# A change to a kernel

A Trainium2 kernel in Tile. Each change is traced through the code before it is run; then its result is given, and at the end why.

## The inputs

From the reference program:

~~~python
D_MODEL = 1024
BATCH = 1
SEQ = 512
DEPTH = 2
CTX_LEN = 256
GRID_W = 64
A_WIDTH = 512
A_GROUPS = 4
CHUNK = 128
B_HEADS = 8
B_QK_DIM = 64
B_V_DIM = 2 * B_QK_DIM
B_WIDTH = B_HEADS * B_V_DIM
QK_COLS = 2 * B_HEADS * B_QK_DIM
Q_BLOCK = 128
ROPE_THETA = 10000.0
C_WIDTH = 512
CONV_W = 3
N_BRANCH = 3
D_FF = 2816
EPS = 1e-6
A_U = 0
A_V = A_U + A_WIDTH
B_Q = A_V + A_WIDTH
B_K = B_Q + QK_COLS
B_V = B_K + QK_COLS
C_IN = B_V + B_WIDTH
GATE = C_IN + 3 * C_WIDTH
IN_COLS = GATE + N_BRANCH * D_MODEL
kernel_name = 'hybrid_sgu_diffattn_shortconv_dit'
_drawn_inputs = setup_inputs
def setup_inputs(seed: int = 0) -> dict:
    key = jax.random.key(seed)
    ks = jax.random.split(key, 32)
    D = D_MODEL
    def nrm(k, shape, scale):
        return jax.random.normal(k, shape, jnp.float32) * scale
    return {
        'x': nrm(ks[0], (BATCH, SEQ, D), 1.0),
        'c': nrm(ks[1], (BATCH, D), 1.0),
        'ctx': nrm(ks[2], (BATCH, CTX_LEN, D), 1.0),
        'c_ctx': nrm(ks[3], (D,), 1.0),
        'ada_w': nrm(ks[4], (DEPTH, D, 6 * D), 0.5 * D ** -0.5),
        'ada_b': nrm(ks[5], (DEPTH, 6 * D), 0.02),
        'norm1_g': 1.0 + nrm(ks[6], (DEPTH, D), 0.02),
        'norm2_g': 1.0 + nrm(ks[7], (DEPTH, D), 0.02),
        'w_in': nrm(ks[8], (DEPTH, D, IN_COLS), D ** -0.5),
        'sgu_ln_g': 1.0 + nrm(ks[9], (DEPTH, A_WIDTH), 0.02),
        'sgu_w': nrm(ks[10], (DEPTH, A_GROUPS, CHUNK, CHUNK), CHUNK ** -0.5),
        'sgu_b': 1.0 + nrm(ks[11], (DEPTH, A_GROUPS, CHUNK), 0.02),
        'q_norm_g': 1.0 + nrm(ks[12], (DEPTH, B_QK_DIM), 0.02),
        'k_norm_g': 1.0 + nrm(ks[13], (DEPTH, B_QK_DIM), 0.02),
        'lam_q1': nrm(ks[14], (DEPTH, B_QK_DIM), 0.1),
        'lam_k1': nrm(ks[15], (DEPTH, B_QK_DIM), 0.1),
        'lam_q2': nrm(ks[16], (DEPTH, B_QK_DIM), 0.1),
        'lam_k2': nrm(ks[17], (DEPTH, B_QK_DIM), 0.1),
        'subln_g': 1.0 + nrm(ks[18], (DEPTH, B_V_DIM), 0.02),
        'conv_w': nrm(ks[19], (DEPTH, CONV_W, C_WIDTH), CONV_W ** -0.5),
        'w_br_a': nrm(ks[20], (DEPTH, A_WIDTH, D), A_WIDTH ** -0.5),
        'w_br_b': nrm(ks[21], (DEPTH, B_WIDTH, D), B_WIDTH ** -0.5),
        'w_br_c': nrm(ks[22], (DEPTH, C_WIDTH, D), C_WIDTH ** -0.5),
        'w_out': nrm(ks[23], (DEPTH, D, D), D ** -0.5),
        'ffn_up': nrm(ks[24], (DEPTH, D, 2 * D_FF), D ** -0.5),
        'ffn_conv_w': nrm(ks[25], (DEPTH, CONV_W, 2 * D_FF), CONV_W ** -0.5),
        'ffn_conv_b': nrm(ks[26], (DEPTH, 2 * D_FF), 0.02),
        'ffn_down': nrm(ks[27], (DEPTH, D_FF, D), D_FF ** -0.5),
    }
def setup_inputs(seed=0):
    import zlib
    import numpy as np
    out = dict(_drawn_inputs(seed))
    spreads = {}
    factors = {'norm1_g': 4.613,
     'norm2_g': 17.838,
     'sgu_ln_g': 50.845,
     'sgu_b': 50.054,
     'q_norm_g': 32.15,
     'k_norm_g': 27.687,
     'lam_q1': 3.558,
     'lam_k1': 11.266,
     'lam_q2': 3.613,
     'lam_k2': 4.852,
     'subln_g': 200.0,
     'ffn_conv_b': 21.031}
    for name, (base, spread) in spreads.items():
        noise = np.random.default_rng([zlib.crc32(name.encode()), seed]).standard_normal(out[name].shape)
        drawn = base * np.exp(spread * noise) if base else spread * noise
        out[name] = __import__('jax').numpy.asarray(drawn.astype(out[name].dtype))
    for name, factor in factors.items():
        out[name] = (out[name] * factor).astype(out[name].dtype)
    return out
~~~

## The kernel

This version passes the check below. Parts that the changes do not touch are left out, as marked.

~~~python
import math
from contextlib import ExitStack
from itertools import islice
import numpy as np
import concourse.bass as bass
import concourse.tile as tile
from concourse import mybir
from concourse.masks import make_identity
F32 = mybir.dt.float32
F32R = mybir.dt.float32r
I32 = mybir.dt.int32
AF = mybir.ActivationFunctionType
ALU = mybir.AluOpType
AX = mybir.AxisListType
PSUM = bass.MemoryType.PSUM
DRAM = bass.MemoryType.DRAM
NL, NC, T, D = 512, 256, 768, 1024
NH, QD, VD = 8, 64, 128
FF = 2816
NFT = FF // 128
EPS = 1e-6
GROUPS = [(0, 8), (8, 16), (16, 22)]
C_U, C_VS, C_Q, C_K, C_V, C_C, C_G = 0, 512, 1024, 2048, 3072, 4096, 5632
PC_ADAB, PC_N1, PC_N2, PC_CW, PC_FW, PC_FB, PC_SUB, PC_LNG = 0, 48, 56, 64, 76, 208, 252, 253
# ... lines 25 to 33 stand in the diff
        act.sort(key=lambda e: e[1] / e[2])
        e = act[0]
        try:
            e[1] += next(e[0])
        except StopIteration:
            act.remove(e)
class Stream:
    def __init__(self, nc, dram, pool, rbufs, sbufs):
        self.nc, self.dram, self.pool = nc, dram, pool
        self.rbufs, self.sbufs = rbufs, sbufs
        self.lo_eng = nc.vector
        self.keys, self.loaded, self.split = [], 0, 0
        self.raw, self.hl = {}, {}
    def load_to(self, n):
        n = min(n, N_HALF)
        while self.loaded < n:
            i = self.loaded
            t = self.pool.tile([128, 1024], F32, tag="wraw", bufs=self.rbufs, name="wraw")
            self.nc.sync.dma_start(t, self.dram[i])
            self.raw[i] = t
            self.loaded += 1
    def split_to(self, n):
        n = min(n, N_HALF)
        while self.split < n:
            i = self.split
            self.load_to(i + 1)
            raw = self.raw.pop(i)
            hi = self.pool.tile([128, 1024], F32R, tag="whi", bufs=self.sbufs, name="whi")
            lo = self.pool.tile([128, 1024], F32R, tag="wlo", bufs=self.sbufs, name="wlo")
            self.nc.scalar.copy(hi, raw)
# ... lines 64 to 74 stand in the diff
        self.split_to(i)
        self.load_to(i + self.rbufs)
class Raw:
    def __init__(self, nc, dram, pool, bufs):
        self.nc, self.dram, self.pool, self.bufs, self.limit = nc, dram, pool, bufs, 0
        self.keys, self.loaded, self.raw = [], 0, {}
    def load_to(self, n):
        while self.loaded < min(n, self.limit):
            i = self.loaded
            t = self.pool.tile([128, 512], F32, tag="araw", bufs=self.bufs, name="araw")
            self.eng.dma_start(t, self.dram[i])
            self.raw[i] = t
            self.loaded += 1
    def start(self, pool, chunks, bufs, eng):
        self.eng = eng
        self.pool, self.bufs = pool, bufs
        self.limit = len(self.keys) + 8 * chunks
        self.load_to(len(self.keys) + min(bufs, 2))
    def take(self, *key):
        i = len(self.keys)
        self.keys.append(key)
        self.load_to(i + 1)
        return self.raw.pop(i)
# ... lines 98 to 104 stand in the diff
        t = pool.tile([128, n], F32, tag=tag + "t", bufs=1, name="rst")
        nv = pool.tile([128, n], F32, tag=tag + "n", bufs=1, name="rsn")
        self.rsqrt_in(y, v, t, nv)
        return y
    def rsqrt_in(self, y, v, t, nv):
        nc = self.nc
        nc.vector.tensor_scalar(y.bitcast(I32), v.bitcast(I32), 1, None, ALU.logical_shift_right)
        nc.vector.tensor_scalar(y.bitcast(I32), y.bitcast(I32), -1, 0x5F3759DF, ALU.mult, ALU.add)
        nc.vector.tensor_scalar(nv, v, -0.5, None, ALU.mult)
        for _ in range(3):
# ... lines 115 to 120 left out
    def gemm(self, w, ks, xs, segs, pss, c0=0, first=True, last=True):
        nc = self.nc
        hi, lo = w
        n = len(ks)
        for i, k in enumerate(ks):
            hh = hi[:, (c0 + k) * 128:(c0 + k + 1) * 128]
            hl = lo[:, (c0 + k) * 128:(c0 + k + 1) * 128]
            xh, xl = xs[k]
            st, sp = first and i == 0, last and i == n - 1
            for (o, m, _), ps in zip(segs, pss):
                nc.tensor.matmul(ps[:, :m], lhsT=hh, rhs=xh[:, o:o + m], start=st, stop=False)
                nc.tensor.matmul(ps[:, :m], lhsT=hh, rhs=xl[:, o:o + m], start=False, stop=False)
# ... lines 133 to 138 stand in the diff
        self.gemm(w, ks or list(range(8)), xs or self.h, segs, pss, c0)
        if ahead:
            self.ws.ahead()
            self.flush()
        return pss
    def flush(self):
# ... lines 145 to 269 stand in the diff
        nc.gpsimd.dma_start(rl[:, 0:RW_N], self.d["rows"][l:l + 1, :].to_broadcast([128, RW_N]))
        cs = self.slots.tile([128, T], F32, tag="A6", name="cs")[:, 0:512].rearrange("p (i b c) -> p i b c", i=2, b=4)
        nc.gpsimd.dma_start(cs, self.d["rope"])
        return rl, cs
    def attn_setup(self, l, pool, rl, cs):
        nc = self.nc
# ... lines 276 to 297 left out
    def qk_proj(self, l, h, pool, st):
# ... lines 299 to 308 left out
        for b in range(6 if l == 0 else 4):
            ps = self.mm.tile([128, 512], F32, tag="mm", name="mm")
            for k in range(8):
                hi, lo = (wa, wb)[k // 4]
                c = (k % 4) * 256
                hh, hl = self.h[k]
# ... lines 315 to 327 left out
            ps = self.mm.tile([128, 512], F32, tag="mm", name="mm")
# ... lines 329 to 341 left out
            pt = self.mm.tile([128, 512], F32, tag="mm", name="mmT")
# ... lines 343 to 379 left out
        ks = pool.tile([128, 4, 128], F32R, tag="ks", bufs=2, name="ks")
# ... lines 381 to 383 left out
    def qk_tr(self, l, h, pool, st):
# ... lines 385 to 389 left out
        for c in range(3):
            qs, ks = st.pop(("rope", c))
            t0 = c * 256
            for v in range(3):
                if v < 2 and c == 2 and l == 1:
                    continue
                pt = self.mm.tile([128, 512], F32R, tag="mm", name="mmT")
# ... lines 397 to 414 left out
        for o, m, _ in ((0, 512, 0), (512, 256, 1)):
            ps = self.mm.tile([128, 512], F32, tag="mm", name="mm")
# ... lines 417 to 425 left out
    def v_tr(self, l, h, pool, st):
# ... lines 427 to 431 left out
        for b0, nb in ((0, 4), (4, 2)):
            pt = self.mm.tile([128, 512], F32, tag="mm", name="mmT")
            for b in range(nb):
                nc.tensor.transpose(pt[:, b * 128:(b + 1) * 128], zv[:, (b0 + b) * 128:(b0 + b + 1) * 128], self.ident)
            pv = pt[:, :nb * 128].rearrange("p (b e) -> p b e", b=nb)
            nc.scalar.copy(vh[:, b0:b0 + nb, :], pv)
            nc.vector.tensor_tensor(vl[:, b0:b0 + nb, :], pv, vh[:, b0:b0 + nb, :].bitcast(F32), ALU.subtract)
            yield 430
    def c_fill(self, l, pool, scr):
        nc = self.nc
        segs = self.segs
# ... lines 443 to 448 stand in the diff
                for q in range(4):
                    self.gemm(w, [2 * q, 2 * q + 1], self.h, ((o, m, 0),), (ps,), first=(q == 0), last=(q == 3))
                    if q == 3:
                        if o == segs[-1][0]:
                            self.ws.ahead()
                        evac(o, m, ps)
                    yield 2.6 * m
        def mul(dst):
# ... lines 457 to 468 stand in the diff
        nc = self.nc
        mn = self.small.tile([128, 2], F32, tag="mn", bufs=2, name="mn")
        sm = self.small.tile([128, 2], F32, tag="sm", bufs=2, name="sm")
        p, ss = [], []
        for a in range(2):
# ... lines 474 to 484 left out
        for a in range(2):
            if nk > 256:
                nc.vector.tensor_reduce(mn[:, a:a + 1], ss[a], AX.X, ALU.min)
            if self.np % 3 < 2:
                pa = self.slots.tile([128, T], F32, tag=f"B{3 + 2 * (self.np % 3) + a}", name="pa")
            else:
                pa = pool.tile([128, T], F32, tag=f"p{a}", bufs=1, name="pa")
# ... lines 492 to 505 left out
    def to_at(self, st, a, nk, j, pool):
# ... lines 507 to 510 left out
        for b0 in range(0, nk // 128, 4):
            nb = min(4, nk // 128 - b0)
            pt = self.mm.tile([128, 512], F32, tag="mm", name="mmT")
            for b in range(nb):
                nc.tensor.transpose(pt[:, b * 128:(b + 1) * 128], a[:, (b0 + b) * 128:(b0 + b + 1) * 128], self.ident)
            pv = pt[:, :nb * 128].rearrange("p (b e) -> p b e", b=nb)
# ... lines 517 to 520 left out
    def av(self, st, kt0, nkt, yb, t0):
        nc = self.nc
        po = self.mm.tile([128, 512], F32, tag="mm", name="mmT")
# ... lines 524 to 529 left out
    def attn(self, l, h, pool, st):
        yb = self.slots.tile([128, T], F32, tag=f"A{h}", name="yb")
        self.yb[h] = yb
        seq = [(0, 0, T), (128, 0, T), (256, 0, T), (384, 0, T)]
        if l == 0:
            seq += [(512, 512, NC), (640, 512, NC)]
        n = len(seq)
        sc, am = {}, {}
        for i in range(n + 4):
            if i >= 4 and (i - 4) % 2:
                tt, kk, nn = seq[i - 4]
                self.av(st, kk // 128, nn // 128, yb, tt - 128)
                yield 1000
            if 0 <= i - 3 < n:
                self.to_at(st, am.pop(i - 3), seq[i - 3][2], (i - 3) % 2, pool)
                yield 700
            if i < n:
                sc[i] = self.scores(pool, st, *seq[i])
            if 0 <= i - 1 < n:
                am[i - 1] = self.combine(*sc.pop(i - 1))
            yield 1300
    def subln(self, l, pool):
        nc = self.nc
        segs = self.segs
        nb = sum(s[1] for s in segs) // 128
# ... lines 555 to 569 left out
        pss = [self.ad.tile([128, 512], F32, tag="ad", name="ssum") for _ in segs]
# ... lines 571 to 578 left out
        v, y, t, nv = [pool.tile([128, T], F32, tag="yk", name="srs") for _ in range(4)]
        for (o, m, _), ps in zip(segs, pss):
# ... lines 581 to 589 left out
                ps = self.mm.tile([128, 512], F32, tag="mm", name="mm")
# ... lines 591 to 595 left out
    def conv(self, dst, src, w, bias, segs, srcs=None):
        nc = self.nc
        for i, (o, m, _) in enumerate(segs):
            s = src[:, o:o + m] if srcs is None else srcs[i][:, :m]
            if bias is None:
                nc.scalar.activation(dst[:, o:o + m], s, AF.Identity, scale=w[1])
            else:
                nc.scalar.activation(dst[:, o:o + m], s, AF.Identity, scale=w[1], bias=bias)
            nc.vector.scalar_tensor_tensor(dst[:, o + 1:o + m], s[:, :m - 1], w[0], dst[:, o + 1:o + m],
                                           ALU.mult, ALU.add)
            nc.vector.scalar_tensor_tensor(dst[:, o:o + m - 1], s[:, 1:], w[2], dst[:, o:o + m - 1],
                                           ALU.mult, ALU.add)
# ... lines 608 to 625 left out
        segs = self.segs
        n = sum(s[1] for s in segs)
        nb = n // 128
        pc = self.pc[l]
# ... lines 630 to 654 left out
            pt = self.mm.tile([128, 512], F32, tag="mm", name="mm")
# ... lines 656 to 672 left out
                ps = self.mm.tile([128, 512], F32, tag="mm", name="mm")
# ... lines 674 to 691 left out
        for _ in lc:
# ... lines 693 to 698 left out
        for (o, m, _), ps in zip(self.segs, pg):
            nc.scalar.activation(s[:, o:o + m], ps[:, :m], AF.Sigmoid)
        return s
    def merge_ac(self, l, pool):
        nc = self.nc
        segs = self.segs
        n = sum(s[1] for s in segs)
        self.mp = []
        for j in range(8):
# ... lines 708 to 710 left out
            pa = self.fm(None, ks=[0, 1, 2, 3], xs=self.ya, w=w, c0=0)
# ... lines 712 to 716 left out
            sc = self.gate(l, 2, j, pool)
# ... lines 718 to 722 left out
    def merge_b(self, l, pool):
        nc = self.nc
        segs = self.segs
# ... lines 726 to 733 left out
        for j in range(8):
            sb = self.gate(l, 1, j, pool)
            yield 7800
            pb = self.fm(("wb", l, j), xs=ybs)
            for (o, m, _), ps in zip(segs, pb):
                nc.vector.tensor_tensor(sb[:, o:o + m], sb[:, o:o + m], ps[:, :m], ALU.mult)
            nc.gpsimd.tensor_tensor(sb[:, :n], sb[:, :n], self.mp[j][:, :n], ALU.add)
            mh = self.slots.tile([128, T], F32R, tag=f"A{j}", name="mh")
            ml = self.slots.tile([128, T], F32R, tag=f"B{j}", name="ml")
            self.split(mh[:, :n], ml[:, :n], sb[:, :n])
            self.m.append((mh, ml))
            yield 7800
    def residual(self, x, pss, g, j, segs):
# ... lines 747 to 760 stand in the diff
        pc = self.pc[l]
        for gi, (j0, j1) in enumerate(GROUPS):
            act = []
            for j in range(j0, j1):
                cs = []
                for v in range(2):
                    pu = self.fm(("up", l, v, j))
                    c = pool.tile([128, T], F32, tag=f"c{v}", bufs=2, name="cv")
                    f = NFT * v + j
                    self.conv(c, None, [pc[:, PC_FW + 44 * q + f:PC_FW + 44 * q + f + 1] for q in range(3)],
                              pc[:, PC_FB + f:PC_FB + f + 1], segs, pu)
                    cs.append(c)
                    if v == 0:
                        self.later.append(lambda c=c: nc.scalar.activation(c[:, :n], c[:, :n], AF.Silu))
                        yield 7800
                def glu(cs=cs, i=j - j0):
                    nc.gpsimd.tensor_tensor(cs[1][:, :n], cs[1][:, :n], cs[0][:, :n], ALU.mult)
                    ah = self.slots.tile([128, T], F32R, tag=f"A{i}", name="ah")
                    al = self.slots.tile([128, T], F32R, tag=f"B{i}", name="al")
                    self.split(ah[:, :n], al[:, :n], cs[1][:, :n])
                    act.append((ah, al))
                if j < j1 - 1:
                    self.later.append(glu)
# ... lines 784 to 795 stand in the diff
        def psum_all():
            es = ExitStack()
            self.ad = es.enter_context(tc.tile_pool(name="ad", bufs=2, space=PSUM))
            self.mm = es.enter_context(tc.tile_pool(name="mm", bufs=6, space=PSUM))
            return es
        def run(g):
            for _ in g:
                pass
        with tc.tile_pool(name="const", bufs=1) as const, tc.tile_pool(name="w", bufs=1) as wp, \
                tc.tile_pool(name="slots", bufs=1) as slots, tc.tile_pool(name="scr", bufs=1, space=DRAM) as scr:
            self.slots, self.small = slots, const
            cc = const.tile([128, 8, 2], F32, name="cc")
            nc.scalar.dma_start(cc, d["cc"])
            self.silu = const.tile([128, 8, 2], F32, name="silu")
# ... lines 810 to 820 stand in the diff
            nc.scalar.copy(self.identr, self.ident)
            self.ones = const.tile([128, 128], F32, name="ones")
            nc.vector.memset(self.ones, 1.0)
            self.pc, self.mod = [], []
            for l in range(2):
                t = const.tile([128, PC_N], F32, name=f"pc{l}")
                nc.scalar.dma_start(t, d["pcol"][l])
                self.pc.append(t)
                self.mod.append([const.tile([128, 48], F32, name=f"mod{l}{s}") for s in range(2)])
            xscr = scr.tile([8, 128, NL], F32, name="xscr")
            cscr = self.cscr = scr.tile([4, 128, T], F32, name="cscr")
            self.yb = [None] * 8
            xpool = tc.tile_pool(name="x0", bufs=1)
            xp = xpool.__enter__()
            xt = []
            mmp = psum_all()
            def load_x():
                t = xp.tile([128, T], F32, tag=f"x{len(xt)}", name="x")
                nc.sync.dma_start(t, d["xT"][len(xt)])
                xt.append(t)
            self.ast.start(xp, 4, 14, nc.sync)
# ... lines 842 to 879 stand in the diff
                            if g is None:
                                return
                            yield from g
                            count -= 1
                    chalf = 7800 if l == 0 else 5200
                    def project(h):
                        yield from self.qk_proj(l, h, ap, st[h])
                        vp = self.v_proj(l, h, ap, st[h])
                        yield next(vp)
                        self.qk_norm(l, h, ap, st[h])
                        yield next(vp)
                        yield next(vp)
                        st[h]["rope", 0] = self.qk_rope(l, 0, ap, st[h])
                        yield from vp
# ... lines 894 to 909 stand in the diff
                self.subg = const.tile([128, 1], F32, tag="subg", bufs=1, name="subg")
                nc.vector.tensor_scalar(self.subg, self.pc[l][:, PC_SUB:PC_SUB + 1], 1.0 - lam_init, None, ALU.mult)
                with tc.tile_pool(name="yk", bufs=16) as yk:
                    class PP:
                        def __init__(self, tmp):
                            self.tmp = tmp
                        def tile(self, shape, dt, tag=None, bufs=None, name=None):
                            if tag == "yk":
                                return yk.tile(shape, dt, tag=tag, name=name)
                            return self.tmp.tile(shape, dt, tag=tag, bufs=bufs or 1, name=name)
                    with tc.tile_pool(name="tmpa", bufs=1) as tmp:
                        pp = PP(tmp)
                        weave((self.branch_a(l, pp), 62000), (self.subln(l, pp), 17000))
                    with tc.tile_pool(name="tmpb", bufs=1) as tmp:
                        pp = PP(tmp)
# ... lines 925 to 931 stand in the diff
                n = sum(s[1] for s in self.segs)
                for k in range(8):
# ... lines 934 to 950 stand in the diff
def build(nc, shapes):
    d = {n: nc.dram_tensor(n, s, F32, kind="ExternalInput").ap() for n, s in shapes.items()}
    out = nc.dram_tensor("outT", (8, 128, NL), F32, kind="ExternalOutput").ap()
    with tile.TileContext(nc) as tc:
        net = Net(tc, d, out)
        with tc.manual_schedule():
            net.run()
    return net
SHAPES = {
    "w": (N_HALF, 128, 1024), "ada": (N_ADA, 128, 512), "cc": (128, 8, 2), "xT": (8, 128, T),
# ... lines 961 to 964 left out
def rope_tables():
# ... lines 966 to 968 left out
    ang = (pos[:, :, None] * inv).reshape(NL, 32).astype(np.float64)
# ... lines 970 to 973 left out
    return np.ascontiguousarray(t.transpose(2, 0, 1, 3))
def ktile(a):
    k, n = a.shape[0] // 128, a.shape[1]
    return a.reshape(k, 128, n).transpose(1, 0, 2).reshape(128, k * n)
def half_of(key, x):
# ... lines 979 to 986 stand in the diff
        return ktile(w[part * 512:(part + 1) * 512][:, cols])
    if kind == "v":
        return ktile(w[:, C_V + key[2] * 128:C_V + (key[2] + 1) * 128])
    if kind == "c":
        c0 = C_C + key[2] * 512 + key[3] * 128
        return ktile(w[:, c0:c0 + 128])
    if kind == "vs":
        c0 = C_VS + key[2] * 128
        return ktile(w[:, c0:c0 + 128])
# ... lines 996 to 1008 left out
        return ktile(x["w_out"][l][:, key[2] * 128:(key[2] + 1) * 128])
# ... lines 1010 to 1013 left out
    j0, j1 = GROUPS[key[2]]
    return ktile(x["ffn_down"][l][j0 * 128:j1 * 128, key[3] * 128:(key[3] + 1) * 128])
def cols(a):
    return a.reshape(-1, 128).T
def layout(x, net):
# ... lines 1019 to 1021 left out
    for i, key in enumerate(net.ws.keys):
# ... lines 1023 to 1025 left out
    ad = np.zeros(SHAPES["ada"], f)
    for i, (l, n, q) in enumerate(net.ast.keys):
        ad[i] = x["ada_w"][l][q * 128:(q + 1) * 128, n * 512:(n + 1) * 512]
# ... lines 1029 to 1053 left out
~~~

## The check

Each version is built for the chip and then run in the instruction-level simulator with its race detector on. The run must end, and the outputs must be finite and agree with the reference within bounds. A version can fail by a data race, a semaphore race, a deadlock, NaN or inf, wrong values, a read of memory that it has not written, or a refusal by the build. The simulator fills memory that was never written with NaN and refuses most reads of bytes that still belong to an earlier tile. Tile gives a tile its slot at its first write; tiles of one tag take their slots in the order in which the code first writes them, while other ready work may be reordered; a deadlock over slots is found when the kernel is built.

## Change 1, to the kernel above

~~~diff
--- before.py
+++ after.py
@@ -25,9 +25,8 @@
 PC_N = 257
 RW_QG, RW_KG, RW_QS, RW_KS, RW_LAM, RW_N = 0, 64, 128, 192, 256, 512
 N_HALF = 2 * (NH * 3 + 12 + 4 + 4 + 24 + 8 + 8 + 8 + 44 + 24)
-N_FULL = 11
-N_HALF += 4 * (24 - N_FULL)
-N_ADA = 8 * N_FULL
+N_ADA = 8 * 24
+N_LAST = 3
 def weave(*gens):
     act = [[g, 0.0, float(tot)] for g, tot in gens]
     while act:
@@ -64,11 +63,11 @@
             self.lo_eng.tensor_tensor(lo, raw, hi.bitcast(F32), ALU.subtract)
             self.hl[i] = (hi, lo)
             self.split += 1
-    def take(self, *key):
+    def take(self, *key, ahead=1):
         i = len(self.keys)
         self.keys.append(key)
-        self.split_to(i + 2)
-        self.load_to(i + 2 + self.rbufs)
+        self.split_to(i + 1 + ahead)
+        self.load_to(i + 1 + ahead + self.rbufs)
         return self.hl.pop(i)
     def ahead(self):
         i = len(self.keys) + 2
@@ -98,7 +97,7 @@
 class Net:
     def __init__(self, tc, d, out):
         self.tc, self.nc, self.d, self.out = tc, tc.nc, d, out
-        self.later = []
+        self.later, self.pre = [], {}
         self.np = 0
     def rsqrt(self, pool, v, n, tag):
         y = pool.tile([128, n], F32, tag=tag + "y", bufs=1, name="rsy")
@@ -133,6 +132,9 @@
             for (o, m, _), ps in zip(segs, pss):
                 nc.tensor.matmul(ps[:, :m], lhsT=hl, rhs=xh[:, o:o + m], start=False, stop=sp)
     def fm(self, key, ks=None, xs=None, segs=None, w=None, c0=0, ahead=True):
+        if key in self.pre:
+            self.flush()
+            return self.pre.pop(key)
         segs = segs or self.segs
         w = w or self.ws.take(*key)
         pss = [self.mm.tile([128, 512], F32, tag="mm", name="mm") for _ in segs]
@@ -145,125 +147,180 @@
         todo, self.later = self.later, []
         for f in todo:
             f()
-    def ada_fin(self, rows, l, n, nr):
-        nc = self.nc
-        pt = self.ad.tile([128, 512], F32, tag="ad", name="ad")
-        for i in range(4):
-            nc.tensor.transpose(pt[:, nr * i:nr * i + nr], rows[0:nr, i * 128:(i + 1) * 128], self.ident[0:nr, 0:nr])
-        pv = pt[:, 0:4 * nr].rearrange("p (i s) -> p s i", s=nr)
-        for s in range(2):
-            m = self.mod[l][s][:, 4 * n:4 * n + 4]
-            nc.vector.tensor_tensor(m, pv[:, s, :], self.pc[l][:, PC_ADAB + 4 * n:PC_ADAB + 4 * n + 4], ALU.add)
-            if nr == 4:
-                nc.vector.tensor_tensor(m, pv[:, s + 2, :], m, ALU.add)
-    def ada_full(self, l, n):
+    def ada_fin(self, cols, l, n):
+        for s, c in enumerate(cols):
+            self.nc.vector.tensor_tensor(self.mod[l][s][:, 4 * n:4 * n + 4], c,
+                                         self.pc[l][:, PC_ADAB + 4 * n:PC_ADAB + 4 * n + 4], ALU.add)
+    def ada_pe(self, l, n):
         nc = self.nc
         ps = self.ad.tile([128, 512], F32, tag="ad", name="ad")
         for q in range(8):
             raw = self.ast.take(l, n, q)
             nc.tensor.matmul(ps[0:2, :], lhsT=self.silu[:, q, :], rhs=raw, start=(q == 0), stop=(q == 7))
             self.ast.load_to(len(self.ast.keys) + self.ast.bufs)
-            yield (ps, 2) if q == 7 else None
-    def ada_split(self, l, n):
-        nc = self.nc
-        ps = self.ad.tile([128, 512], F32, tag="ad", name="ad")
-        for q in range(4):
-            hi, lo = self.ws.take("ada", l, n, q)
-            for kk in range(2):
-                k = 2 * q + kk
-                for i, w in enumerate((hi, lo)):
-                    nc.tensor.matmul(ps, lhsT=self.silur[:, 4 * k:4 * k + 128], rhs=w[:, kk * 512:(kk + 1) * 512],
-                                     start=(k == 0 and i == 0), stop=(k == 7 and i == 1))
-            self.ws.ahead()
-            yield (ps, 4) if q == 3 else None
+            if q < 7:
+                yield 1000
+        rows = self.small.tile([2, 512], F32, tag="adarow", bufs=1, name="adarow")
+        nc.scalar.copy(rows, ps[0:2, :])
+        yield 1000
+        def fin():
+            pt = self.ad.tile([128, 512], F32, tag="ad", name="ad")
+            for i in range(4):
+                nc.tensor.transpose(pt[:, 2 * i:2 * i + 2], rows[:, i * 128:(i + 1) * 128], self.ident[0:2, 0:2])
+            pv = pt[:, 0:8].rearrange("p (i s) -> p s i", s=2)
+            self.ada_fin([pv[:, s, :] for s in range(2)], l, n)
+        yield fin
+    def ada_dve(self, l, n):
+        nc = self.nc
+        ns = 2 if l == 0 or n < 4 else 1
+        acc = [self.ast.pool.tile([128, 512], F32, tag=f"aacc{s}", bufs=2, name="aacc") for s in range(ns)]
+        for q in range(8):
+            raw = self.ast.take(l, n, q)
+            for s in range(ns):
+                sc = self.silu[:, q, s:s + 1]
+                if q == 0:
+                    nc.vector.tensor_scalar(acc[s], raw, sc, None, ALU.mult)
+                else:
+                    nc.vector.scalar_tensor_tensor(acc[s], raw, sc, acc[s], ALU.mult, ALU.add)
+            self.ast.load_to(len(self.ast.keys) + self.ast.bufs)
+            yield 500 * ns
+        def fin():
+            pt = self.ad.tile([128, 512], F32, tag="ad", name="ad")
+            for s in range(ns):
+                for i in range(4):
+                    nc.tensor.matmul(pt[:, 4 * s + i:4 * s + i + 1], lhsT=acc[s][:, i * 128:(i + 1) * 128],
+                                     rhs=self.ones[:, 0:1], start=True, stop=True)
+            self.ada_fin([pt[:, 4 * s:4 * s + 4] for s in range(ns)], l, n)
+        yield fin
     def ada_chunks(self, f, lst):
         pend = None
         for l, n in lst:
             for i, r in enumerate(f(l, n)):
                 if pend and i == 1:
-                    self.ada_fin(*pend)
+                    pend()
                     pend = None
-                if r:
-                    ps, nr = r
-                    rows = self.small.tile([4, 512], F32, tag="adarow", bufs=1, name="adarow")
-                    self.nc.scalar.copy(rows[0:nr, :], ps[0:nr, :])
-                    pend = (rows, l, n, nr)
-                yield 1000
+                if callable(r):
+                    pend = r
+                else:
+                    yield r
         if pend:
-            self.ada_fin(*pend)
-        yield 1000
+            pend()
+        yield 500
     def scales(self, l, which):
         nc = self.nc
         g = self.pc[l][:, (PC_N1, PC_N2)[which]:(PC_N1, PC_N2)[which] + 8]
         b0 = 24 * which
         res = []
-        for s in range(2):
+        for s in range(2 if l == 0 or which == 0 else 1):
             a = self.small.tile([128, 8], F32, tag=f"A{s}", bufs=2, name="acol")
             nc.vector.scalar_tensor_tensor(a, self.mod[l][s][:, b0 + 8:b0 + 16], 1.0, g, ALU.add, ALU.mult)
             res.append((a, self.mod[l][s][:, b0:b0 + 8]))
         return res
-    def sq_acc(self, pool, k, x, n, eng=None):
+    def sq_acc(self, pool, k, x, o, m):
         nc = self.nc
         if k == 0:
-            self.acc = pool.tile([128, T], F32, tag="nacc", bufs=1, name="nacc")
-            nc.scalar.activation(self.acc[:, :n], x[:, :n], AF.Square)
+            if o == 0:
+                self.acc = pool.tile([128, T], F32, tag="nacc", bufs=1, name="nacc")
+            nc.scalar.activation(self.acc[:, o:o + m], x[:, o:o + m], AF.Square)
         else:
             s = pool.tile([128, T], F32, tag="nsq", bufs=2, name="nsq")
-            nc.scalar.activation(s[:, :n], x[:, :n], AF.Square)
-            (eng or nc.vector).tensor_tensor(self.acc[:, :n], self.acc[:, :n], s[:, :n], ALU.add)
-    def norm_stat(self, segs):
-        nc = self.nc
-        nb = sum(s[1] for s in segs) // 128
-        n = nb * 128
-        v = self.small.tile([128, 6], F32, tag="nv", bufs=1, name="nv")
-        for b0 in range(0, nb, 4):
-            b1 = min(nb, b0 + 4)
-            ps = self.mm.tile([128, 512], F32, tag="mm", name="mm")
-            for b in range(b0, b1):
-                nc.tensor.matmul(ps[:, (b - b0) * 128:(b - b0 + 1) * 128], lhsT=self.acc[:, b * 128:(b + 1) * 128],
-                                 rhs=self.ones, start=True, stop=True)
-            nc.vector.tensor_scalar(v[:, b0:b1], ps.rearrange("p (b c) -> p b c", c=128)[:, 0:b1 - b0, 0],
-                                    1.0 / D, EPS, ALU.mult, ALU.add)
-        yield 2000
-        r = self.rsqrt(self.small, v[:, 0:nb], nb, f"n{nb}")
-        rp = []
-        for b0 in range(0, nb, 4):
-            b1 = min(nb, b0 + 4)
-            ps = self.mm.tile([128, 512], F32, tag="mm", name="mm")
-            for b in range(b0, b1):
-                nc.tensor.matmul(ps[:, (b - b0) * 128:(b - b0 + 1) * 128], lhsT=r[:, b:b + 1].to_broadcast([128, 128]),
-                                 rhs=self.ident, start=True, stop=True)
-            rp.append(ps)
-        self.rp = rp
-    def norm_all(self, pool, l, which, xt, segs):
-        yield 4000
-        yield from self.norm_stat(segs)
-        yield from self.norm_apply(pool, l, which, xt, segs)
-    def norm_apply(self, pool, l, which, xt, segs):
-        nc = self.nc
-        sc = self.scales(l, which)
+            nc.scalar.activation(s[:, o:o + m], x[:, o:o + m], AF.Square)
+            nc.vector.tensor_tensor(self.acc[:, o:o + m], self.acc[:, o:o + m], s[:, o:o + m], ALU.add)
+    def norm_stat(self, o, m):
+        nc = self.nc
+        nb = m // 128
+        ps = self.mm.tile([128, 512], F32, tag="mm", name="mm")
+        for b in range(nb):
+            nc.tensor.matmul(ps[:, b * 128:(b + 1) * 128], lhsT=self.acc[:, o + b * 128:o + (b + 1) * 128],
+                             rhs=self.ones, start=True, stop=True)
+        v = self.small.tile([128, nb], F32, tag=f"nv{nb}", bufs=2, name="nv")
+        nc.vector.tensor_scalar(v, ps.rearrange("p (b c) -> p b c", c=128)[:, 0:nb, 0], 1.0 / D, EPS, ALU.mult, ALU.add)
+        return self.rsqrt(self.small, v, nb, f"n{nb}")
+    def norm_rows(self, pool, r, o, m):
+        nc = self.nc
+        if o == 0:
+            self.rb = pool.tile([128, T], F32, tag="rb", bufs=1, name="rb")
+        ps = self.mm.tile([128, 512], F32, tag="mm", name="mm")
+        for b in range(m // 128):
+            nc.tensor.matmul(ps[:, b * 128:(b + 1) * 128], lhsT=r[:, b:b + 1].to_broadcast([128, 128]),
+                             rhs=self.ident, start=True, stop=True)
+        nc.scalar.copy(self.rb[:, o:o + m], ps[:, :m])
+    def norm_h(self):
         self.h = []
-        n = sum(s[1] for s in segs)
+        for k in range(8):
+            hh = self.slots.tile([128, T], F32R, tag=f"H{2 * k}", name="hh")
+            hl = self.slots.tile([128, T], F32R, tag=f"H{2 * k + 1}", name="hl")
+            self.h.append((hh, hl))
+    def norm_apply(self, pool, sc, xt, seg):
+        nc = self.nc
+        o, m, s = seg
+        a, b = sc[s]
         def scaled(k):
-            t = pool.tile([128, T], F32, tag="nsq", bufs=2, name="nt")
-            for o, m, s in segs:
-                a, b = sc[s]
-                nc.vector.scalar_tensor_tensor(t[:, o:o + m], xt[k][:, o:o + m], a[:, k:k + 1],
-                                               self.rp[o // 512][:, :m], ALU.mult, ALU.mult)
+            t = pool.tile([128, T], F32, tag="nsq", bufs=2, name="nt")[:, :m]
+            nc.vector.scalar_tensor_tensor(t, xt[k][:, o:o + m], a[:, k:k + 1], self.rb[:, o:o + m], ALU.mult, ALU.mult)
             return t
         t = scaled(0)
         for k in range(8):
-            hh = self.slots.tile([128, T], F32R, tag=f"H{2 * k}", name="hh")
-            hl = self.slots.tile([128, T], F32R, tag=f"H{2 * k + 1}", name="hl")
-            for o, m, s in segs:
-                nc.scalar.activation(hh[:, o:o + m], t[:, o:o + m], AF.Identity, bias=sc[s][1][:, k:k + 1])
+            hh, hl = (q[:, o:o + m] for q in self.h[k])
+            nc.scalar.activation(hh, t, AF.Identity, bias=b[:, k:k + 1])
             t1 = scaled(k + 1) if k < 7 else None
-            for o, m, s in segs:
-                nc.vector.scalar_tensor_tensor(hl[:, o:o + m], t[:, o:o + m], sc[s][1][:, k:k + 1],
-                                               hh[:, o:o + m].bitcast(F32), ALU.add, ALU.subtract)
+            nc.vector.scalar_tensor_tensor(hl, t, b[:, k:k + 1], hh.bitcast(F32), ALU.add, ALU.subtract)
             t = t1
-            self.h.append((hh, hl))
-            yield 3000
+            yield
+    def parts(self):
+        return [(0, 512, 0), (512, 256, 1)] if len(self.segs) == 2 else [(0, 256, 0), (256, 256, 0)]
+    def place(self, pss, o, m):
+        return pss[1] if len(pss) == 2 and o else pss[0][:, o:o + m]
+    def norm_pre(self, pool, l, which, xt, parts, keys, segs, ra=None):
+        pa, pb = parts
+        if ra is None:
+            ra = self.norm_stat(*pa[:2])
+        sc = self.scales(l, which)
+        self.norm_rows(pool, ra, *pa[:2])
+        self.norm_h()
+        ws, pss = [], []
+        ga = self.norm_apply(pool, sc, xt, pa)
+        use_b = pb[0] in [s[0] for s in segs] or segs[0][1] > pb[0]
+        next(ga)
+        rb = None
+        for k in range(8):
+            for i, key in enumerate(keys):
+                if k == 0:
+                    ws.append(self.ws.take(*key, ahead=0))
+                    pss.append([self.mm.tile([128, 512], F32, tag="mm", name="mm") for _ in segs])
+                self.gemm(ws[i], [k], self.h, [pa], [self.place(pss[i], *pa[:2])], first=(k == 0), last=(k == 7))
+            if k < 7:
+                next(ga)
+            if k == 2:
+                rb = self.norm_stat(*pb[:2])
+            if k == 4:
+                self.norm_rows(pool, rb, *pb[:2])
+        gb = self.norm_apply(pool, sc, xt, pb)
+        for k in range(8):
+            next(gb)
+            if use_b:
+                for i in range(len(keys)):
+                    self.gemm(ws[i], [k], self.h, [pb], [self.place(pss[i], *pb[:2])], first=(k == 0), last=(k == 7))
+        for key, p in zip(keys, pss):
+            self.pre[key] = p
+        self.ws.ahead()
+    def tail(self, pool, keys, ks, xs, resid, parts):
+        pa, pb = parts
+        ws = [self.ws.take(*key, ahead=0 if i else len(keys) - 1) for i, key in enumerate(keys)]
+        m0 = 8 - len(keys)
+        for i, w in enumerate(ws):
+            ps = self.mm.tile([128, 512], F32, tag="mm", name="mm")
+            self.gemm(w, ks, xs, [pa], [ps])
+            resid(m0 + i, pa, ps)
+        r = None
+        for i, w in enumerate(ws):
+            ps = self.mm.tile([128, 512], F32, tag="mm", name="mm")
+            self.gemm(w, ks, xs, [pb], [ps])
+            self.ws.split_to(len(self.ws.keys) + i + 1)
+            if i == 0:
+                r = self.norm_stat(*pa[:2])
+            resid(m0 + i, pb, ps)
+        return r
     def attn_load(self, l):
         nc = self.nc
         rl = self.slots.tile([128, T], F32, tag="A7", name="rl")
@@ -443,6 +500,11 @@
         n = sum(s[1] for s in segs)
         pc = self.pc[l]
         def half(b, i, evac):
+            pss = self.pre.pop(("c", l, b, i), None)
+            if pss:
+                for (o, m, _), ps in zip(segs, pss):
+                    evac(o, m, ps)
+                return
             w = self.ws.take("c", l, b, i)
             for o, m, _ in segs:
                 ps = self.mm.tile([128, 512], F32, tag="mm", name="mm")
@@ -457,12 +519,21 @@
             def f(o, m, ps):
                 nc.vector.tensor_tensor(dst[:, o:o + m], dst[:, o:o + m], ps[:, :m], ALU.mult)
             return f
+        ps = {}
+        def first(i):
+            ps[i] = self.slots.tile([128, T], F32, tag=("B7", "A5")[i == 1], name="cp")
+            return half(1, i, lambda o, m, q: nc.scalar.copy(ps[i][:, o:o + m], q[:, :m]))
+        for g in (first(0), half(2, 0, mul(ps[0])), first(1)):
+            for _ in g:
+                pass
+        yield
         for i in range(4):
-            p = self.slots.tile([128, T], F32, tag="B7", name="cp")
-            yield half(1, i, lambda o, m, ps: nc.scalar.copy(p[:, o:o + m], ps[:, :m]))
-            yield half(2, i, mul(p))
-            c = pool.tile([128, T], F32, tag="cc", bufs=1, name="cc")
-            self.conv(c, p, [pc[:, PC_CW + 4 * j + i:PC_CW + 4 * j + i + 1] for j in range(3)], None, segs)
+            if i > 1:
+                yield first(i)
+            if i:
+                yield half(2, i, mul(ps[i]))
+            c = pool().tile([128, T], F32, tag="cc", bufs=1, name="cc")
+            self.conv(c, ps[i], [pc[:, PC_CW + 4 * j + i:PC_CW + 4 * j + i + 1] for j in range(3)], None, segs)
             yield half(0, i, mul(c))
             nc.sync.dma_start(scr[i][:, :n], c[:, :n])
     def scores(self, pool, st, t0, k0, nk):
@@ -747,14 +818,16 @@
         for (o, m, s), ps in zip(segs, pss):
             self.nc.vector.scalar_tensor_tensor(x[:, o:o + m], ps[:, :m], self.mod[self.l][s][:, g + j:g + j + 1],
                                                 x[:, o:o + m], ALU.mult, ALU.add)
-    def w_out(self, l, pool, tmp, xt):
-        n = sum(s[1] for s in self.segs)
-        for j in range(8):
+    def w_out(self, l, pool, xt):
+        def resid(j, p, ps):
+            self.residual(xt[j], [ps], 16, j, [p])
+            self.sq_acc(pool, j, xt[j], *p[:2])
+        for j in range(8 - N_LAST):
             po = self.fm(("wo", l, j), xs=self.m)
-            self.residual(xt[j], po, 16, j, self.segs)
-            self.sq_acc(tmp, j, xt[j], n)
-            yield 7800
-    def ffn(self, l, pool, xt, after):
+            for s, ps in zip(self.segs, po):
+                resid(j, s, ps)
+        return self.tail(pool, [("wo", l, j) for j in range(8 - N_LAST, 8)], list(range(8)), self.m, resid, self.parts())
+    def ffn(self, l, pool, xt, xp, after):
         nc = self.nc
         segs = self.segs
         n = sum(s[1] for s in segs)
@@ -784,12 +857,20 @@
                 else:
                     glu()
                 yield 7800
-            for mt in range(8):
-                pd = self.fm(("dn", l, gi, mt), ks=list(range(j1 - j0)), xs=act)
-                self.residual(xt[mt], pd, 40, mt, segs)
-                if gi == 2:
-                    after(mt)
+            ks = list(range(j1 - j0))
+            cut = gi == 2 and l == 0
+            for mt in range(8 - N_LAST if cut else 8):
+                pd = self.fm(("dn", l, gi, mt), ks=ks, xs=act)
+                for s, ps in zip(segs, pd):
+                    self.residual(xt[mt], [ps], 40, mt, [s])
+                    if gi == 2:
+                        after(mt, s)
                 yield 7800
+            if cut:
+                def resid(mt, p, ps):
+                    self.residual(xt[mt], [ps], 40, mt, [p])
+                    after(mt, p)
+                self.tail_r = self.tail(xp, [("dn", l, gi, mt) for mt in range(8 - N_LAST, 8)], ks, act, resid, self.parts())
     def run(self):
         tc, nc, d = self.tc, self.nc, self.d
         S_FULL, S_LAT = ((0, 512, 0), (512, 256, 1)), ((0, 512, 0),)
@@ -810,11 +891,6 @@
             nc.scalar.activation(self.silu, cc, AF.Silu)
             self.ws = Stream(nc, d["w"], wp, 2, 3)
             self.ast = Raw(nc, d["ada"], None, 0)
-            self.silur = const.tile([128, 160], F32R, name="silur")
-            sv = self.silur[:, 0:32].rearrange("p (k s) -> p k s", s=4)
-            nc.vector.memset(self.silur.bitcast(F32), 0.0)
-            nc.scalar.copy(sv[:, :, 0:2], self.silu)
-            nc.vector.tensor_tensor(sv[:, :, 2:4], self.silu, sv[:, :, 0:2].bitcast(F32), ALU.subtract)
             self.ident = const.tile([128, 128], F32, name="ident")
             make_identity(nc, self.ident)
             self.identr = const.tile([128, 128], F32R, name="identr")
@@ -842,38 +918,36 @@
             for k in range(4):
                 self.ast.load_to(3 * k + 3)
                 load_x()
-            ada0 = self.ada_chunks(self.ada_full, [(0, n) for n in range(4)])
+            ada0 = self.ada_chunks(self.ada_pe, [(0, n) for n in range(4)])
             for k in range(8):
                 for _ in range(3):
                     next(ada0)
                 if len(xt) < 8:
                     load_x()
-                self.sq_acc(xp, k, xt[k], T)
+                for o, m, _ in S_FULL:
+                    self.sq_acc(xp, k, xt[k], o, m)
             self.ws.load_to(2)
-            st0 = self.norm_stat(S_FULL)
-            weave((islice(ada0, 5), 5000), (st0, 3500))
+            self.segs = S_FULL
+            r = self.norm_stat(0, 512)
             self.ws.split_to(2)
             run(ada0)
-            run(self.norm_apply(xp, 0, 0, xt, S_FULL))
-            ada_m = {0: [(0, n) for n in (4, 5, 6, 7, 8, 9, 10, 11)], 1: [(1, 9)]}
-            ada_f = {0: [(1, 0), (1, 1), (1, 2), (1, 3)], 1: []}
-            ada_n2 = {0: [(1, n) for n in (4, 5)], 1: [(1, 10), (1, 11)]}
-            ada_n1 = {0: [], 1: [(1, 6), (1, 7), (1, 8)]}
+            ada_m = {0: [(0, n) for n in range(4, 12)], 1: [(1, n) for n in range(4, 12)]}
+            ada_f = {0: [(1, n) for n in range(4)], 1: []}
             for l in range(2):
                 self.l = l
-                self.segs = S_FULL
                 tabs = self.attn_load(l)
-                if l:
-                    weave((self.norm_all(xp, l, 0, xt, S_FULL), 30000),
-                          (self.ada_chunks(self.ada_full, ada_n1[l]), 8000 * len(ada_n1[l]) + 1000))
+                segs = S_LAT if l else S_FULL
+                self.norm_pre(xp, l, 0, xt, self.parts(), [("c", l, b, i) for b, i in ((1, 0), (2, 0), (1, 1))], segs, r)
+                self.segs = segs
+                ap = None
+                cgen = self.c_fill(l, lambda: ap, cscr)
+                next(cgen)
                 mmp.close()
                 xpool.__exit__(None, None, None)
-                self.segs = S_FULL if l == 0 else S_LAT
                 with tc.tile_pool(name="attn", bufs=1) as ap, tc.tile_pool(name="pmm", bufs=4, space=PSUM) as self.mm, \
                         tc.tile_pool(name="ps", bufs=2, space=PSUM) as self.sp:
                     self.ws.lo_eng = nc.gpsimd
                     st = [dict() for _ in range(8)]
-                    cgen = self.c_fill(l, ap, cscr)
                     def fill(count):
                         while count:
                             g = next(cgen, None)
@@ -894,16 +968,15 @@
                     def turn(h, count):
                         weave((self.qk_tr(l, h, ap, st[h]), 6800), (fill(count), count * chalf))
                         run(self.v_tr(l, h, ap, st[h]))
-                    run(fill(1))
                     self.attn_setup(l, ap, *tabs)
                     run(project(0))
-                    turn(0, 2)
+                    turn(0, 1)
                     for h in range(8):
                         if h < 7:
                             weave((self.attn(l, h, ap, st[h]), 20200 if l == 0 else 15200), (project(h + 1), 23500))
                             turn(h + 1, 1)
                         else:
-                            weave((self.attn(l, h, ap, st[h]), 20200 if l == 0 else 15200), (fill(99), 2 * chalf))
+                            weave((self.attn(l, h, ap, st[h]), 20200 if l == 0 else 15200), (fill(99), chalf))
                 self.ws.lo_eng = nc.vector
                 mmp = psum_all()
                 lam_init = 0.8 - 0.6 * math.exp(-0.3 * l)
@@ -925,7 +998,8 @@
                         def merge():
                             yield from self.merge_ac(l, pp)
                             yield from self.merge_b(l, pp)
-                        weave((merge(), 312000), (self.ada_chunks(self.ada_split, ada_m[l]), 4000 * len(ada_m[l]) + 1000))
+                        self.ast.start(tmp, len(ada_m[l]), 3, nc.gpsimd)
+                        weave((merge(), 312000), (self.ada_chunks(self.ada_dve, ada_m[l]), 8000 * len(ada_m[l]) + 1000))
                 xpool = tc.tile_pool(name=f"x{l + 1}", bufs=1)
                 xp = xpool.__enter__()
                 xt = []
@@ -934,17 +1008,20 @@
                     t = xp.tile([128, T], F32, tag=f"x{k}", name="x")
                     nc.gpsimd.dma_start(t[:, :n], d["xT"][k] if l == 0 else xscr[k])
                     xt.append(t)
-                self.ast.start(xp, len(ada_n2[l]) + (len(ada_n1[1]) if l == 0 else 0), 4, nc.gpsimd)
-                run(self.w_out(l, xp, xp, xt))
-                weave((self.norm_all(xp, l, 1, xt, self.segs), 30000), (self.ada_chunks(self.ada_full, ada_n2[l]), 8000 * len(ada_n2[l]) + 1000))
+                r = self.w_out(l, xp, xt)
+                self.norm_pre(xp, l, 1, xt, self.parts(), [("up", l, 0, 0), ("up", l, 1, 0), ("up", l, 0, 1)], self.segs, r)
                 with tc.tile_pool(name="ff", bufs=1) as fp:
-                    def after(mt):
+                    def after(mt, s):
+                        if s[0] == 0 and l == 0:
+                            nc.sync.dma_start(xscr[mt], xt[mt][:, :NL])
                         if l == 0:
-                            nc.sync.dma_start(xscr[mt], xt[mt][:, :NL])
-                            self.sq_acc(xp, mt, xt[mt], T)
+                            self.sq_acc(xp, mt, xt[mt], *s[:2])
                         else:
                             nc.sync.dma_start(self.out[mt], xt[mt][:, :NL])
-                    weave((self.ffn(l, fp, xt, after), 530000), (self.ada_chunks(self.ada_split, ada_f[l]), 4000 * len(ada_f[l]) + 1000))
+                    self.ast.start(fp, len(ada_f[l]), 3, nc.gpsimd)
+                    weave((self.ffn(l, fp, xt, xp, after), 530000),
+                          (self.ada_chunks(self.ada_dve, ada_f[l]), 8000 * len(ada_f[l]) + 1000))
+                r = getattr(self, "tail_r", None)
             mmp.close()
             xpool.__exit__(None, None, None)
         assert len(self.ws.keys) == N_HALF and len(self.ast.keys) == N_ADA, (len(self.ws.keys), len(self.ast.keys))
@@ -979,8 +1056,6 @@
     kind, l = key[0], key[1]
     w = x["w_in"][l]
     dp = d_perm()
-    if kind == "ada":
-        return ktile(x["ada_w"][l][key[3] * 256:(key[3] + 1) * 256, key[2] * 512:(key[2] + 1) * 512])
     if kind == "qk":
         h, part = key[2], key[3]
         cols = np.concatenate([b + a * 512 + h * 64 + dp for b in (C_Q, C_K) for a in range(2)])
~~~

### Trace

**1. Hunks.**
- Constants: `N_HALF` loses the ada halves, `N_ADA = 192`, `N_LAST = 3`.
- `take` gains `ahead`. Tags `whi`, `wlo` and `wraw` are affected.
- `self.pre` caches finished PSUM tiles, and `fm` pops from it.
- `ada_pe` and `ada_dve` replace the old ada code. They use tags `ad`, `adarow` [2,512] and the new `aacc{s}`.
- `scales` changes only its range; `sq_acc`, `norm_stat`, `norm_rows` and `norm_apply` now work per part, with a new SBUF tag `rb`.
- New `norm_pre` and `tail` use tags `mm`, `whi` and `wlo`.
- `c_fill` runs three halves early, with `cp` in B7 and A5.
- `w_out` and, at l=0, `ffn` end in `tail`.
- `run` drops `silur`, changes the ada lists, and starts `ast` in `tmp` and `fp`.
- The host layout drops the "ada" key.

**2. Counts.**
- Raw takes are 4+8+4+8+0 = 24 chunks × 8 = 192, which equals `N_ADA`.
- Per layer the stream takes 24 + 12 c + 4 + 4 + 24 + 8 + 8 + 8 wo + 44 up + 24 dn. Keys served from `pre` are taken once, in `norm_pre`.
- `fill` yields for i=0: half0; i=1: half2, half0; i=2 and i=3: three each. That totals 9. `turn(0,1)` and the turns for h+1=1..7 consume 8, and `fill(99)` consumes the last.
- `ada0` takes 24 `next` calls against 4×8+1 yields, and `run` drains the rest.

**3. Stream slots (`sbufs=3`) in `tail`.** Do three held weights and a lookahead fit?
- With keys i, i+1, i+2, the first take has `ahead=2`, so `split_to(i+3)`. The previous `fm` ran `ahead()` to `split_to(i+2)`. Tile i+2 takes the slot of i−1, whose gemm is already written.
- In the pb loop, `split_to(len(keys)+i+1)` = i+4, i+5, i+6. Each follows the last gemm on the weight whose slot it needs.
- The following `norm_pre` takes with `ahead=0` find those three already split. Its closing `ahead()` splits two more after all gemms.
- The first `norm_pre` has 0 and 1 split by `split_to(2)`. Key 2 splits tile 2 into the third slot.
- Each raw load needs the slot of a raw tile whose split is written earlier. No cycle appears.

**4. `mm` slots (6) in `norm_pre`, two segments.** Three keys × 2 segments = 6 tiles, plus `norm_stat` and `norm_rows` tiles. Is that a deadlock?
- Slots are taken at first write. `norm_rows(pa)` takes one, freed by the `scalar.copy` into `rb`.
- At k=0 only `pss[i][0]` is written, holding 3 slots.
- At k=2 `norm_stat(pb)` takes a fourth and releases it. At k=4 `norm_rows(pb)` does the same.
- `pss[i][1]` are first written in the gb loop, giving 6 of 6.
- After norm1, `next(cgen)` evacuates all three keys through `half` with no new `mm` tile, before `mmp.close()`.
- After norm2, `ffn` pops ("up",0,0), ("up",1,0) and ("up",0,1) and reads them in `conv`. The new tile for ("up",1,1) comes after the first readers.
- The `ad` pool stays separate, so PSUM use is 6+2 banks.

**5. Accumulation groups in one bank, l=1 norm2.** Parts are (0,256) and (256,256), and `place` gives both halves of `pss[0]`.
- The Trainium skill, "PSUM — Partial Sum Buffer", states that `first_mm` clears the written-bits of the whole bank but not the data, so two open groups would corrupt each other.
- Group a runs k=0..7 completely before group b's `first=(k == 0)`, and matmuls complete in program order on TensorE. Group a's data survives and nothing accumulates on it later.
- The readers in `conv` come after both groups.
- For l=1 norm1, `self.segs` is still `S_FULL`, so pb=(512,256,1). `use_b` is `512 in [0]` or `512 > 512`, which is False. `h` columns 512..767 are still written for keys and values.
- In `ada_dve.fin`, each single-column matmul has `start=True, stop=True` and overwrites its own column. Columns read are 0..4·ns−1, all written.

**6. Statistics.**
- `sq_acc` allocates `acc` at k=0, o=0. In `w_out`, j=0..4 cover every segment.
- `tail` adds pa for j=5,6,7, then calls `norm_stat(pa)` at i=0 of the pb loop, so the pa sum is complete. The pb sum completes before `norm_stat(pb)` in `norm_pre`.
- For l=1, j<5 cover 0..512 as one segment and `tail` covers 0..256 and 256..512.
- Can `ra` and `rb` share an rsqrt slot? For l=1 norm2 both use tag `n2y` with `bufs=1`. `ra` is read in `norm_rows(pa)`, which is written before `norm_stat(pb)`, so the slot frees.
- `nsq` with 2 buffers holds t(k) and t(k+1). `hl` reads t(k) before t(k+2) is written.
- The `next(ga)` count is 1+7 = 8, and `h[k]` is produced before gemm k.
- `xscr[mt]` is stored when `s[0] == 0`, after the residual on 0..512. In `tail` that is pa. Later pb writes touch 512..767 only.

**7. `mod` coverage.**
- For l=1, n≥4, `ns=1` leaves `mod[1][1][:, 16:48]` unwritten. Its readers would be `residual` with s=1 or `scales(1,1)`. At l=1 the segments and parts after norm1 all have s=0, and `scales(1,1)` loops `range(1)`.
- `scales(1,0)` reads columns 0..15 for both s, written by `ada_f[0]` (n=0..3, ns=2) during ffn 0.
- Columns 16..47 come from `ada_m`, finished inside the merge `weave` before `w_out`.
- `ada_dve` forms `acc[p,c] = Σ_q raw·silu[p,q,s]`. The matmul with `ones[:, 0:1]` sums over p, leaving column c on its partition, the same layout as the transposed rows.

**8. `ada_dve` scheduling.**
- `aacc` has 2 buffers. `pend()` of chunk n runs at i=1 of chunk n+1, and chunk n+2 writes after that.
- `araw` has 3 buffers. After take i, `load_to(i+1+3)` needs the slot of tile i, whose readers are already written.
- The loads sit on the gpsimd queue, which also carries merge adds and `glu` multiplies. Each load that reuses an `araw` slot waits on vector work written earlier.
- `limit` stops loading at the chunk end, so no tile outlives `tmp` or `fp`.
- The old start of 14 buffers in `xp` is fully consumed by 32 takes.

**9. `c_fill` slots.**
- The tuple `(first(0), half(2, 0, mul(ps[0])), first(1))` evaluates `first(0)` first, so `ps[0]` exists.
- A5 holds `cp` for i=1 and later `yb` for h=5. The last read of `ps[1]` is the `conv` at the fourth `next(cgen)` of the fill sequence, in `turn(3, 1)`, before `attn(5)`. At l=1 the earlier A5 tile, `ah`, is finished.
- B7 is rewritten by `first(2)` after the conv of i=0.
- `attn_setup` (lines 276–297) is left out, so any use of A5 there cannot be checked.

**10. Legality.**
- The `matmul` with one moving fp32 column has plain F32 operands and a 4-byte PSUM output. The Trainium skill does not say that N=1 is refused, and the operand shapes [128,128] × [128,1] → [128,1] are consistent.
- The new vector instructions have at most one PSUM input, and both SBUF inputs start at partition 0.

**11. SBUF space.**
- `xp` gains `rb` at 3072 B per partition. It loses 4 `araw` buffers (8192 B) in x1 and x2, and `const` loses `silur` (640 B).
- x0 grows by 3072 B while only const, w and slots are live.
- `fp` gains 3×2048 + 4×2048 = 14336 B, so the ffn phase grows by about 8.6 KiB net.
- `tmpb` gains 14336 B beside `yk`. Resident space is slots 32×3072 = 98304, w 8×4096 = 32768 and yk 16×3072 = 49152, which sums to 180224. Adding 14336 gives 194560, plus const of roughly 5 KiB, against about 212992 usable. That leaves about 13 KiB for the merge temporaries.
- Those temporaries are in left-out lines, so the total cannot be formed.

**12. Weighing.** No fault follows from the printed lines. The riskiest new access is the six-tile `mm` set in `norm_pre`. It is closed because `pss[i][1]` is first written only in the `gb` loop, after `norm_stat(pb)` and `norm_rows(pb)` release their tiles. The open risk is SBUF space in the merge phase. The version is expected to pass.

Verdict before the run: it passes the check (chance of passing: 66 in 100).

### Result

The version passed the check.

## Why change 1 passed

A near version read memory that it had not written, or went out of bounds:

~~~text
RuntimeError: Attempt to read data for sbuf tensor mod11_88 (id: 16) accessed memory that's uninitialized
~~~

From that version to this one:

~~~diff
--- before.py
+++ after.py
@@ -212,5 +212,5 @@
         b0 = 24 * which
         res = []
-        for s in range(2):
+        for s in range(2 if l == 0 or which == 0 else 1):
             a = self.small.tile([128, 8], F32, tag=f"A{s}", bufs=2, name="acol")
             nc.vector.scalar_tensor_tensor(a, self.mod[l][s][:, b0 + 8:b0 + 16], 1.0, g, ALU.add, ALU.mult)
~~~

The change saves work in `ada_dve` with `ns = 2 if l == 0 or n < 4 else 1`. For l=1 and n=4..11, `ada_fin` receives one column block and writes only `self.mod[1][0]`. So `mod11` holds columns 0..15 (n=0..3, written through `ada_f[0]`), and columns 16..47 are never written.

The place most exposed is `scales(1, 1)`, called from the second `norm_pre` of layer 1. There `b0 = 24`, and the instruction reads `self.mod[l][s][:, b0 + 8:b0 + 16]`, columns 32..39. With `for s in range(2):` it reads those columns of `mod11` as well. That is the near version's message, an uninitialized read of `mod11_88`. The message names the tensor but not the instruction; the single differing line fixes it as this one.

The line `range(2 if l == 0 or which == 0 else 1)` removes the read. Nothing needs `sc[1]` there: `parts()` gives (0,256,0) and (256,256,0) when `segs` is `S_LAT`, and `residual` at l=1 also sees only s=0. `scales(1, 0)` keeps both s and reads columns 0..15, which are written.

The deciding rule comes from the message: in the simulator a vector instruction may not read unwritten SBUF bytes, even if its result is unused. In the earlier kernel, `ada_fin` looped `for s in range(2)` for every chunk, so all 48 columns were written. On a chip the stray result would feed nothing (not run).

The trace in hindsight. Step 7 decided it: it found `mod[1][1][:, 16:48]` unwritten and closed the read on `range(1)` in `scales`. Step 12 ranked the six `mm` tiles as riskiest; the near run points at step 7's read instead.

Step 9 is off by one head: "in `turn(3, 1)`" should be `turn(2, 1)`, and "fourth" should be third. The bare `yield` is taken by the early `next(cgen)`, so the yields run half0(0), half2(1), half0(1) at the first, second and third `next` of the fill sequence: `turn(0)` gives half0(0), `turn(1)` half2(1), `turn(2)` runs the `conv` on `ps[1]`. The true place is the third `next`, in `turn(2, 1)`, still before `attn(5)`.

Two figures of step 11 are also off. Its own terms, 14336 + 3072 − 8192 − 640, give 8576 bytes, which is about 8.4 KiB and not 8.6. Some of the printed `const` tiles (`ident`, `identr`, `ones`, `pc`, `mod`, `cc`, `silu`, `adarow`) already sum to 6536 bytes and not roughly 5 KiB, which leaves under 12 KiB for the merge temporaries.

Steps 9 (`attn_setup`) and 11 (merge temporaries) rested on left-out lines. The pass settles the SBUF space and the builder's acceptance of the one-column matmul.

To carry over. When a change stops computing part of a table for some layer or stream (here `ns = 1`), list the columns left unwritten and check every loop that reads the table, including reads whose result is never used.
